# A change to a kernel

A Trainium2 kernel in raw Bass. Each change is traced through the code before it is run; then its result is given, and at the end why.

## The inputs

From the reference program:

~~~python
D_MODEL = 1024
BATCH = 1
SEQ = 512
DEPTH = 1
CHUNK = 64
SB_BLOCK = 128
SB_HEADS = 8
SB_HEAD_DIM = 64
SB_WIDTH = SB_HEADS * SB_HEAD_DIM
RET_HEADS = 8
RET_QK_DIM = 64
RET_V_DIM = 128
RET_QK_WIDTH = RET_HEADS * RET_QK_DIM
RET_V_WIDTH = RET_HEADS * RET_V_DIM
IN_COLS = 3 * SB_WIDTH + 2 * RET_QK_WIDTH + 2 * RET_V_WIDTH
N_BRANCHES = 2
ROPE_BASE = 10000.0
N_GROUPS = 4
EXPERTS_PER_GROUP = 4
N_EXPERTS = N_GROUPS * EXPERTS_PER_GROUP
TOP_K_IN_GROUP = 2
D_FF_EXPERT = 512
EPS = 1e-6
HEAD_DIM = 64
MIX_WIDTH = D_MODEL
N_HEADS_A = (MIX_WIDTH // 2) // HEAD_DIM
N_HEADS_B = (MIX_WIDTH // 2) // HEAD_DIM
D_NOPE = HEAD_DIM
D_ROPE = HEAD_DIM // 2
KV_RANK = 2 * HEAD_DIM
V_DIM = HEAD_DIM
IDX_HEADS = 8
IDX_DIM = HEAD_DIM
TOPK_MAX = 256
Q_BLOCK = 128
DILATED_PATTERNS = ((128, 1), (512, 4), (2048, 16))
CROSS_HEADS = 4
CROSS_HEAD_DIM = D_MODEL // CROSS_HEADS
MEM_TOKENS = 256
D_FF = 4 * D_MODEL
ROPE_THETA = 10000.0
NORM_EPS = 1e-6
_drawn_inputs = setup_inputs
def setup_inputs(seed=0):
    out = dict(first_inputs(seed))
    for name, value in second_inputs(seed + 1).items():
        if name != "x":
            out[name + "_2"] = value
    return out
def setup_inputs(seed=0):
    import zlib
    import numpy as np
    out = dict(_drawn_inputs(seed))
    spreads = {}
    factors = {'b_gate': 3.686,
     'ret_norm_g': 3.066,
     'b_group_router': 3.861,
     'b_expert_router': 4.508,
     'norm_mix_g_2': 3.004,
     'kv_norm_g_2': 8.0,
     'norm_cross_g_2': 8.0,
     'norm_mem_g_2': 8.0,
     'norm_mlp_g_2': 9.664,
     'norm_final_g_2': 7.425}
    for name, (base, spread) in spreads.items():
        noise = np.random.default_rng([zlib.crc32(name.encode()), seed]).standard_normal(out[name].shape)
        drawn = base * np.exp(spread * noise) if base else spread * noise
        out[name] = __import__('jax').numpy.asarray(drawn.astype(out[name].dtype))
    for name, factor in factors.items():
        out[name] = (out[name] * factor).astype(out[name].dtype)
    return out
~~~

## The kernel

This version passes the check below. Parts that the changes do not touch are left out, as marked.

~~~python
import numpy as np
import concourse.bass as bass
from concourse import mybir
F32 = mybir.dt.float32
FR = mybir.dt.float32r
I32 = mybir.dt.int32
U32 = mybir.dt.uint32
ACT = mybir.ActivationFunctionType
ALU = mybir.AluOpType
AX = mybir.AxisListType
P = 128
D = 1024
S = 512
KT = D // P
TB = S // P
HEADS = 8
# ... lines 17 to 21 left out
MEM = 256
# ... lines 23 to 41 left out
LAYERS = [("sb_q", 2), ("sb_k", 2), ("sb_v", 2), ("gate_sb", 4), ("sb_out", 2),
          ("ret_q", 2), ("ret_k", 2), ("ret_v", 4), ("ret_g", 4), ("gate_ret", 4), ("ret_out", 4), ("out", 4),
          ("q_idx", 2), ("k_idx", 1), ("ckv_wi", 1), ("q_nope", 2), ("q_rope", 2), ("k_rope", 1),
          ("q_b", 2), ("k_b", 2), ("v_b", 2), ("out2", 4), ("k_mem", 4), ("v_mem", 4), ("q_cross", 4),
# ... lines 46 to 57 left out
def build(nc, d, stop=None):
# ... lines 59 to 68 left out
    x_hi = at("x_hi", 48, [P, KT, S], FR)
    x_lo = at("x_lo", 64, [P, KT, S], FR)
# ... lines 71 to 77 left out
    before = at("before", 130, [P, P])
# ... lines 79 to 110 left out
        pool.tensor_tensor(w_lo[c % RING][:, :], raw[c % RING][:, :], w_hi[c % RING][:, :].bitcast(F32),
                           ALU.subtract).then_inc(lo_ready, 1)
    def loop(eng, n, body):
        if n == 1:
            body(0)
        else:
            with eng.Fori(0, n) as i:
                body(i)
    def turns(name):
        n = N_OF[name]
        return (n // 2, 2) if n % 2 == 0 else (1, 1)
    def per_chunk(name):
        return TILES_OF.get(name, 2 * N_OF[name]) // N_OF[name]
    def dense_sync(sp, name):
        n, k = turns(name)
        c0 = FIRST_CHUNK[name]
        loop(sp, n, lambda i: [load_chunk(sp, c0 + 4 + b, i) for b in range(k)])
    def dense_pool(pool, name, after=None):
        n, k = turns(name)
        c0 = FIRST_CHUNK[name]
        def body(i):
            for b in range(k):
                if after:
                    after(pool, i, b)
                split_lo(pool, c0 + 2 + b, i)
        loop(pool, n, body)
    def dense_act(act, name, evac=None):
        n, k = turns(name)
        c0, t0, per = FIRST_CHUNK[name], FIRST_TILE[name], per_chunk(name)
        def body(i):
            for b in range(k):
                for m in range(per if evac else 0):
                    j = per * b + m
                    act.wait_ge(tile_done, t0 + 1 + j + k * per * i)
                    act.wait_ge(consts_landed, N_CONSTS)
                    evac(act, i, j, (t0 + j) % 4)
                split_hi(act, c0 + 2 + b, t0 + per * (b + 1), i, k * per * i)
        loop(act, n, body)
    def dense_vector(dve, name, evac):
        n, k = turns(name)
        t0, per = FIRST_TILE[name], per_chunk(name)
        assert n == 1 or (k * per) % 4 == 0
        def body(i):
            for j in range(k * per):
                evac(dve, i, j, (t0 + j) % 4)
        loop(dve, n, body)
    def three_pass(pe, out, lh, ll, rh, rl, first, last):
# ... lines 158 to 164 stand in the diff
            pe.wait_ge(bank_free, t0 + 4)
        def body(i):
            for b in range(k):
                slot = (c0 + b) % RING
                wh = w_hi[slot][:, :].rearrange("p (m k n) -> p m k n", k=kts, n=P)
                wl = w_lo[slot][:, :].rearrange("p (m k n) -> p m k n", k=kts, n=P)
                pe.wait_ge(lo_ready, c0 + b + 1 + k * i)
                for m in range(per):
                    j = per * b + m
# ... lines 174 to 179 stand in the diff
                                            kt == 0, kt == kts - 1)
                        else:
                            mm = three_pass(pe, psum[:, bank, 0:n_tok], wh[:, m, kt, :], wl[:, m, kt, :],
                                            ah[:, kt, 0:n_tok], al[:, kt, 0:n_tok], kt == 0, kt == kts - 1)
                    mm.then_inc(tile_done, 1)
        if between:
            body(0)
            between()
            body(1)
        else:
            loop(pe, n, body)
    n_squared, n_added, n_summed, n_rooted, n_inverted, n_scaled, n_high, n_low = (
        sem("norm_" + x) for x in ("squared", "added", "summed", "rooted", "inverted", "scaled", "high", "low"))
    norms = {"all": 0, "split": 0}
    class Norm:
        def __init__(self, tag, x, gain, temps_kb, n_tok=S, hi=None, lo=None, out=None, bank=0):
            self.x, self.gain, self.n, self.hi, self.lo, self.out, self.bank = x, gain, n_tok, hi, lo, out, bank
            self.u, self.s = norms["all"], KT * norms["split"]
            norms["all"] += 1
            norms["split"] += hi is not None
            self.sq = [at(f"{tag}_sq{b}", temps_kb + 2 * b, [P, n_tok]) for b in range(2)]
            self.sum = at(f"{tag}_sum", temps_kb + 4, [P, n_tok])
            self.rms = at(f"{tag}_rms", temps_kb + 6, [P, n_tok])
            self.rstd = at(f"{tag}_rstd", temps_kb + 8, [P, n_tok])
            self.y = [at(f"{tag}_y{b}", temps_kb + 10 + 2 * b, [P, n_tok]) for b in range(3)] if hi is not None else None
        def wait_scaled(self, eng, n):
            eng.wait_ge(n_scaled, KT * self.u + n)
        def wait_split(self, eng, n=KT):
            eng.wait_ge(n_low, self.s + n)
        def act(self, act, arrived):
            sq0, add0 = KT * self.u, (KT - 1) * self.u
            for kt in range(KT):
                arrived(act, kt)
                if kt >= 2:
                    act.wait_ge(n_added, add0 + kt - 1)
                act.activation(self.sq[kt % 2][:, :], self.x[:, kt, :], ACT.Square).then_inc(n_squared, 1)
            act.wait_ge(n_summed, self.u + 1)
            act.activation(self.rms[:, :], psum[:, self.bank, 0:self.n], ACT.Sqrt, scale=1.0 / D, bias=col("eps"))\
               .then_inc(n_rooted, 1)
            if self.hi is not None:
                for kt in range(KT):
                    act.wait_ge(n_scaled, sq0 + kt + 1)
                    act.activation(self.hi[:, kt, :], self.y[kt % 3][:, :], ACT.Copy).then_inc(n_high, 1)
        def vector(self, dve, arrived):
            sq0, add0 = KT * self.u, (KT - 1) * self.u
            arrived(dve, KT - 1)
            for kt in range(1, KT):
# ... lines 227 to 236 left out
            def low(kt):
                dve.wait_ge(n_high, self.s + kt + 1)
                dve.tensor_tensor(self.lo[:, kt, :], self.y[kt % 3][:, :], self.hi[:, kt, :].bitcast(F32),
                                  ALU.subtract).then_inc(n_low, 1)
            for kt in range(KT):
# ... lines 242 to 246 left out
                if self.hi is not None and kt >= 1:
                    low(kt - 1)
            if self.hi is not None:
                low(KT - 1)
        def pe(self, pe):
            pe.wait_ge(n_added, (KT - 1) * (self.u + 1))
            pe.matmul(psum[:, self.bank, 0:self.n], ones[:, :], self.sum[:, :], start=True, stop=True)\
              .then_inc(n_summed, 1)
# ... lines 255 to 260 left out
    sb_q = at("sb_q", 144, [P, 4, S])
    sb_k = at("sb_k", 152, [P, 4, S])
    sb_v = at("sb_v", 160, [P, TB, S])
    x_landed = [sem(f"x_landed{g}") for g in range(4)]
    norm1 = Norm("norm1", res, "mix", 170, hi=x_hi, lo=x_lo)
    CONSTS = [("ident", ident), ("neg_tri", neg_tri), ("before", before), ("cos64", cos64), ("sin64", sin64),
              ("cos32", cos32), ("sin32", sin32), ("cols", cols)]
    N_CONSTS = 16 * len(CONSTS)
    fills = sem("fills")
    with nc.Block() as block:
        @block.sync
        def _(sp):
            for g in range(4):
                sp.dma_start(res[:, 2 * g:2 * g + 2, :], d["x"][:, 2 * g:2 * g + 2, :]).then_inc(x_landed[g], 16)
            for name, tile in CONSTS:
                sp.dma_start(tile[:, :], d[name]).then_inc(consts_landed, 16)
            for c in range(4):
                load_chunk(sp, c)
            for name in ("sb_q", "sb_k", "sb_v"):
                dense_sync(sp, name)
        @block.gpsimd
        def _(pool):
            pool.memset(ones[:, :], 1.0).then_inc(fills, 1)
            pool.memset(neg_ones[:, :], -1.0).then_inc(fills, 1)
            for c in range(RING):
                split_lo(pool, c)
            for name in ("sb_q", "sb_k", "sb_v"):
                dense_pool(pool, name)
        @block.vector
        def _(dve):
            dve.wait_ge(consts_landed, N_CONSTS)
            norm1.vector(dve, lambda e, kt: [e.wait_ge(x_landed[g], 16) for g in range(4)])
        @block.scalar
        def _(act):
            act.wait_ge(consts_landed, N_CONSTS)
            act.sem_inc(bank_free, 4)
            norm1.act(act, lambda e, kt: e.wait_ge(x_landed[kt // 2], 16))
            for c in range(RING):
                split_hi(act, c, 0)
            dense_act(act, "sb_q", lambda e, i, j, bank: e.activation(
                sb_q[:, j, :], psum[:, bank, :], ACT.Copy, scale=HD ** -0.5).then_inc(bank_free, 1))
            dense_act(act, "sb_k", lambda e, i, j, bank: e.activation(
                sb_k[:, j, :], psum[:, bank, :], ACT.Copy).then_inc(bank_free, 1))
            dense_act(act, "sb_v", lambda e, i, j, bank: e.activation(
                sb_v[:, j % 4, 256 * (j // 4):256 * (j // 4) + 256], psum[:, bank, 0:256], ACT.Copy)
                .then_inc(bank_free, 1))
        @block.tensor
# ... lines 308 to 315 stand in the diff
    zw = [at(f"sb_weight{b}", 178 + 5 * b, [P, SPAN]) for b in range(2)]
    Z = [flat[:, 1536 * b:1536 * b + SPAN] for b in range(2)]
    z_done, a_done, e_done, ln_done, l_done, lm_done, c_done, w_done, wm_done, y_done, y_high, y_low = (
        sem("sb_" + n) for n in ("scores", "abs", "exp", "ln", "softplus", "masked", "logs", "weights",
                                 "weights_masked", "values", "high", "low"))
    def span(j):
        n = S - P * j
        return SEG[n], n
    with nc.Block() as block:
        @block.tensor
        def _(pe):
            pe.wait_ge(bank_free, FIRST_TILE["gate_sb"] + 4)
            def scores(h):
                r = HD * (h % 2)
                if h >= 2:
                    pe.wait_ge(w_done, h - 1)
                for j in range(TB):
                    o, n = span(j)
                    mm = pe.matmul(Z[h % 2][:, o:o + n], sb_k[r:r + HD, h // 2, j * P:(j + 1) * P],
                                   sb_q[r:r + HD, h // 2, j * P:S], start=(j != 3), stop=True, skip_group_check=True)
                mm.then_inc(z_done, 1)
            def logs(h):
                pe.wait_ge(lm_done, h + 1)
                for j in range(TB):
                    o, n = span(j)
                    mm = pe.matmul(Z[h % 2][:, o:o + n], neg_tri[:, :], za[h % 2][:, o:o + n],
                                   start=False, stop=True, skip_group_check=True)
                    for j2 in range(j + 1, TB):
                        o2, n2 = span(j2)
                        mm = pe.matmul(Z[h % 2][:, o + n - n2:o + n], neg_ones[:, :], za[h % 2][:, o2:o2 + n2],
                                       start=False, stop=True, skip_group_check=True)
                mm.then_inc(c_done, 1)
            def values(h):
                r = HD * (h % 2)
                pe.wait_ge(wm_done, h + 1)
                if h >= 4:
                    pe.wait_ge(y_low, (h - 4) // 2 + 1)
                for j in range(TB):
                    o, n = span(j)
                    mm = pe.matmul(psum[r:r + HD, 6 + h // 2 % 2, S - n:S], sb_v[:, j, h * HD:(h + 1) * HD],
                                   zw[h % 2][:, o:o + n], start=(j == 0), stop=(j == TB - 1), skip_group_check=True)
                mm.then_inc(y_done, 1)
            scores(0)
            for h in range(HEADS):
                if h + 1 < HEADS:
                    scores(h + 1)
                logs(h)
# ... lines 363 to 366 left out
        def _(dve):
# ... lines 368 to 371 left out
            def low(p):
                dve.wait_ge(y_high, p + 1)
                dve.tensor_tensor(y_lo[:, p, :], psum[:, 6 + p % 2, :], y_hi[:, p, :].bitcast(F32), ALU.subtract)\
                   .then_inc(y_low, 1)
            for h in range(HEADS):
                softplus(h)
                if h >= 3 and h % 2 == 1:
                    low(h // 2 - 1)
            low(3)
        @block.scalar
        def _(act):
# ... lines 383 to 396 left out
            def high(p):
                act.wait_ge(y_done, 2 * p + 2)
                act.activation(y_hi[:, p, :], psum[:, 6 + p % 2, :], ACT.Copy).then_inc(y_high, 1)
            log1p(0)
            for h in range(HEADS):
# ... lines 402 to 404 left out
                if h >= 3 and h % 2 == 1:
                    high(h // 2 - 1)
            high(3)
# ... lines 408 to 454 left out
    with nc.Block() as block:
# ... lines 456 to 485 left out
        def _(pe):
            dense_pe(pe, "gate_sb", x_hi, x_lo)
            dense_pe(pe, "sb_out", y_hi, y_lo, kts=4)
            dense_pe(pe, "ret_q", x_hi, x_lo)
            dense_pe(pe, "ret_k", x_hi, x_lo)
            dense_pe(pe, "ret_v", x_hi, x_lo, token_major=True)
# ... lines 492 to 501 left out
    with nc.Block() as block:
# ... lines 503 to 543 left out
        def _(dve):
# ... lines 545 to 553 left out
            def norm(h):
# ... lines 555 to 559 left out
            for h in range(HEADS):
                decayed(h)
                if h >= 2:
                    norm(h - 2)
            norm(HEADS - 2)
            norm(HEADS - 1)
# ... lines 566 to 584 left out
    g_mul, g_hi, g_lo, m_add, m_hi, m_lo = (
        sem("mix_" + n) for n in ("gated", "gated_high", "gated_low", "sum", "high", "low"))
    norm2 = Norm("norm2", res, "ffn", 176, out=at("hn", 144, [P, KT, S]))
    hn = norm2.out
    with nc.Block() as block:
# ... lines 590 to 599 left out
        def _(act):
            t0, c0 = FIRST_TILE["ret_g"], FIRST_CHUNK["ret_g"]
            def high(t):
                act.wait_ge(g_mul, t + 1)
                act.activation(y_hi[:, t, :], g_tmp[t % 4][:, :], ACT.Copy).then_inc(g_hi, 1)
            for t in range(KT):
# ... lines 606 to 611 left out
                if t >= 1:
                    high(t - 1)
            high(KT - 1)
# ... lines 615 to 618 left out
            for t in range(KT):
                act.wait_ge(m_add, t + 1)
                act.activation(x_hi[:, t, :], mix[:, t, :], ACT.Copy).then_inc(m_hi, 1)
# ... lines 622 to 626 left out
        def _(dve):
# ... lines 628 to 640 left out
            def mix_low(t):
                dve.wait_ge(m_hi, t + 1)
                dve.tensor_tensor(x_lo[:, t, :], mix[:, t, :], x_hi[:, t, :].bitcast(F32), ALU.subtract).then_inc(m_lo, 1)
# ... lines 644 to 661 left out
        def _(pe):
            dense_pe(pe, "ret_g", x_hi, x_lo)
            dense_pe(pe, "gate_ret", x_hi, x_lo, drain=False)
            pe.wait_ge(g_lo, KT)
            dense_pe(pe, "ret_out", y_hi, y_lo)
            pe.wait_ge(m_lo, KT)
            dense_pe(pe, "out", x_hi, x_lo)
# ... lines 669 to 997 left out
    norm3 = Norm("norm3", res, "mix2", 154, hi=x_hi, lo=x_lo, bank=5)
# ... lines 999 to 1069 left out
    with nc.Block() as block:
# ... lines 1071 to 1189 left out
        def _(pe):
            dense_pe(pe, "q_idx", x_hi, x_lo)
            dense_pe(pe, "k_idx", x_hi, x_lo)
# ... lines 1193 to 1197 left out
            for kt in range(KT):
                mm = three_pass(pe, psum[:, t0 % 4, :], wh[:, 0, kt, :], wl[:, 0, kt, :], x_hi[:, kt, :], x_lo[:, kt, :],
                                kt == 0, kt == KT - 1)
            mm.then_inc(tile_done, 1)
            for q in range(TB):
                for kt in range(KT):
                    tok = slice(q * P, (q + 1) * P)
                    out = psum[:, (t0 + 1) % 4, q * HEADS:(q + 1) * HEADS]
                    pe.matmul(out, x_hi[:, kt, tok], wh[:, 1, kt, 0:HEADS], start=(q == 0 and kt == 0), stop=False,
                              skip_group_check=True)
                    pe.matmul(out, x_hi[:, kt, tok], wl[:, 1, kt, 0:HEADS], start=False, stop=False,
                              skip_group_check=True)
                    mm = pe.matmul(out, x_lo[:, kt, tok], wh[:, 1, kt, 0:HEADS], start=False, stop=(kt == KT - 1),
# ... lines 1211 to 1224 left out
            dense_pe(pe, "q_nope", x_hi, x_lo)
# ... lines 1226 to 1240 left out
            for name in ("q_rope", "k_rope", "q_b", "k_b"):
                dense_pe(pe, name, x_hi, x_lo)
            dense_pe(pe, "v_b", x_hi, x_lo, token_major=True)
    if stop == "proj":
        return dump(nc, d, sem, [(q_lat, 0, 8)])
    A_HEADS = 2 * HEADS
# ... lines 1247 to 1256 left out
    with nc.Block() as block:
# ... lines 1258 to 1262 left out
        def _(pe):
# ... lines 1264 to 1268 left out
                    o = SEG[n]
                    out, q = Z[h % 2][:, o:o + n], slice(qt * P, (qt + 1) * P)
                    if h < HEADS:
                        r = 32 * (h % 4)
                        parts = [(q_lat[:, h, q], c_kv[:, 0:n]), (q_r[r:r + 32, h // 4, q], k_r[r:r + 32, 0:n])]
                    else:
                        r, g = 32 * (h % 4), 2 * (h % HEADS // 4)
                        parts = [(q_b[r:r + 32, g + half, q], k_b[r:r + 32, g + half, 0:n]) for half in range(2)]
                    for k, (lhs, rhs) in enumerate(parts):
                        mm = pe.matmul(out, lhs, rhs, start=(k == 0 and qt != 0), stop=(k == 1), skip_group_check=True)
                mm.then_inc(s_done, 1)
            def transposes(h):
                pe.wait_ge(s_norm, h + 1)
                for j in range(TB):
                    o, n = span(j)
                    for qt in range(j, TB):
                        src = SEG[P * (qt + 1)] + P * j
                        dst = o + P * (qt - j)
                        mm = pe.transpose(Z[h % 2][:, dst:dst + P], score[h % 2][:, src:src + P], ident[:, :])
                mm.then_inc(t_done, 1)
            def values(h):
                r = HD * (h % 2)
                pe.wait_ge(t_read, h + 1)
                if h < HEADS:
                    if h >= 1:
                        pe.wait_ge(ol_read, h)
                    out = psum[:, 6, :]
                else:
                    out = psum[r:r + HD, 7, :]
                    if h % 2 == 0:
                        pe.wait_ge(av_low, h // 2)
                for j in range(TB):
                    o, n = span(j)
                    lhs = c_tok[:, j, :] if h < HEADS else v_b[:, j, (h % HEADS) * HD:(h % HEADS + 1) * HD]
                    mm = pe.matmul(out[:, S - n:S], lhs, prob_t[h % 2][:, o:o + n], start=(j == 0), stop=(j == TB - 1),
                                   skip_group_check=True)
                mm.then_inc(ol_done if h < HEADS else av_done, 1)
            def from_latents(h):
                r = HD * (h % 2)
                pe.wait_ge(ol_read, h + 1)
                if h % 2 == 0 and h >= 2:
                    pe.wait_ge(av_low, h // 2)
                pe.matmul(psum[r:r + HD, 7, :], w_uv[:, h, :], o_lat[h % 2][:, :], start=True, stop=True)\
                  .then_inc(av_done, 1)
            pe.wait_ge(bank_free, FIRST_TILE["out2"] + 4)
            pe.wait_ge(a_in, 32)
            scores(0)
# ... lines 1316 to 1327 stand in the diff
                dve.wait_ge(av_high, p + 1)
                dve.tensor_tensor(y_lo[:, p, :], psum[:, 7, :], y_hi[:, p, :].bitcast(F32), ALU.subtract)\
                   .then_inc(av_low, 1)
            def softmax(h):
                b = h % 2
                scale = (HD + 32) ** -0.5 if h < HEADS else HD ** -0.5
                dve.wait_ge(s_done, h + 1)
                if h >= 2:
                    dve.wait_ge(t_done, h - 1)
                if h == HEADS:
                    dve.wait_ge(a_in, 32)
                link(dve, dve.tensor_tensor(score[b][:, :], Z[b], (bias if h < HEADS else dil_bias)[:, :], ALU.add))
                for qt in range(TB):
                    n = P * (qt + 1)
                    ins = dve.tensor_reduce(smax[b][:, qt:qt + 1], score[b][:, SEG[n]:SEG[n] + n], AX.X, ALU.max)
                link(dve, ins)
                dve.tensor_scalar(snmax[b][:, :], smax[b][:, :], -scale, None, ALU.mult).then_inc(s_read, 1)
            def normalise(h):
                b = h % 2
                dve.wait_ge(s_exp, h + 1)
                link(dve, dve.reciprocal(sinv[b][:, :], ssum[b][:, :]))
                for qt in range(TB):
                    n = P * (qt + 1)
                    ins = dve.tensor_scalar(score[b][:, SEG[n]:SEG[n] + n], score[b][:, SEG[n]:SEG[n] + n],
                                            sinv[b][:, qt:qt + 1], None, ALU.mult)
# ... lines 1353 to 1363 stand in the diff
            def high(p):
                act.wait_ge(av_done, 2 * p + 2)
                act.activation(y_hi[:, p, :], psum[:, 7, :], ACT.Copy).then_inc(av_high, 1)
            def exp(h):
                b = h % 2
                scale = (HD + 32) ** -0.5 if h < HEADS else HD ** -0.5
                act.wait_ge(s_read, h + 1)
                for qt in range(TB):
                    n = P * (qt + 1)
                    ins = act.activation(score[b][:, SEG[n]:SEG[n] + n], score[b][:, SEG[n]:SEG[n] + n], ACT.Exp,
                                         bias=snmax[b][:, qt:qt + 1], scale=scale, accum_out=ssum[b][:, qt:qt + 1])
                ins.then_inc(s_exp, 1)
            def copy_t(h):
                act.wait_ge(t_done, h + 1)
                if h >= 2:
                    act.wait_ge(ol_done, min(h - 1, HEADS))
                if h - 2 >= HEADS:
                    act.wait_ge(av_done, h - 1)
                act.activation(prob_t[h % 2][:, :], Z[h % 2], ACT.Copy).then_inc(t_read, 1)
            def copy_latents(h):
                act.wait_ge(ol_done, h + 1)
                if h >= 2:
                    act.wait_ge(av_done, h - 1)
# ... lines 1387 to 1399 stand in the diff
    m_high = at("mem_hi", 144, [P, KT, MEM], FR)
    m_low = at("mem_lo", 152, [P, KT, MEM], FR)
    mem = at("mem", 176, [P, KT, MEM])
    norm_mem = Norm("norm_mem", mem, "mem", 184, n_tok=MEM, hi=m_high, lo=m_low, bank=5)
    norm_cross = Norm("norm_cross", res, "cross", 160, hi=x_hi, lo=x_lo, bank=4)
    norm_mlp = Norm("norm_mlp", res, "mlp", 160, hi=x_hi, lo=x_lo, bank=4)
    qc = at("q_cross", 160, [P, KT, S])
    kc = at("k_cross", 176, [P, KT, MEM])
    vc = at("v_cross", 184, [P, MEM // P, D])
    cs = [at(f"cross_score{b}", 144 + 4 * b, [P, TB, MEM]) for b in range(2)]
    ct = [at(f"cross_prob_t{b}", 152 + 4 * b, [P, MEM // P, S]) for b in range(2)]
    cmx, cnm, csm, cin = ([at(f"{n}{b}", 192 + (4 * i + b) / 32, [P, TB]) for b in range(2)]
                          for i, n in enumerate(("cmax", "cnmax", "csum", "cinv")))
    mem_landed, cs_done, cs_max, cs_exp, cs_norm, ct_done2, ct_read2, cv_done, cv_high, cv_low = (
        sem("cross_" + n) for n in ("mem", "scores", "max", "exp", "normed", "probs_t", "probs_t_read", "values",
                                    "values_high", "values_low"))
    def add_residual(dve, name):
        t0 = FIRST_TILE[name]
        for t in range(KT):
            dve.wait_ge(tile_done, t0 + t + 1)
            dve.tensor_tensor(res[:, t, :], res[:, t, :], psum[:, (t0 + t) % 4, :], ALU.add).then_inc(bank_free, 1)
    with nc.Block() as block:
        names = ("out2", "k_mem", "v_mem", "q_cross", "o_cross")
        @block.sync
        def _(sp):
            sp.dma_start(mem[:, :, :], d["mem"]).then_inc(mem_landed, 16)
            for name in names:
                dense_sync(sp, name)
        @block.gpsimd
        def _(pool):
            for name in names:
                dense_pool(pool, name)
        @block.scalar
        def _(act):
            norm_mem.act(act, lambda e, kt: e.wait_ge(mem_landed, 16))
            dense_act(act, "out2")
            norm_cross.act(act, lambda e, kt: e.wait_ge(bank_free, FIRST_TILE["out2"] + kt + 5))
            dense_act(act, "k_mem", lambda e, i, j, bank: e.activation(
                kc[:, bass.ds(4 * i + j, 1), :], psum[:, bank:bank + 1, 0:MEM], ACT.Copy).then_inc(bank_free, 1))
            dense_act(act, "v_mem", lambda e, i, j, bank: e.activation(
                vc[:, j % 2, bass.ds(512 * i + 256 * (j // 2), 256)], psum[:, bank, 0:256], ACT.Copy)
                .then_inc(bank_free, 1))
            dense_act(act, "q_cross", lambda e, i, j, bank: e.activation(
                qc[:, bass.ds(4 * i + j, 1), :], psum[:, bank:bank + 1, :], ACT.Copy).then_inc(bank_free, 1))
            def exp(h):
                act.wait_ge(cs_max, h + 1)
                for q in range(TB):
# ... lines 1447 to 1450 left out
            def copy_t(h):
                act.wait_ge(ct_done2, h + 1)
                if h >= 2:
                    act.wait_ge(cv_done, 2 * (h - 1))
                act.activation(ct[h % 2][:, :, :].rearrange("p m n -> p (m n)"), flat[:, 2048:3072], ACT.Copy)\
                   .then_inc(ct_read2, 1)
            def high(t):
                act.wait_ge(cv_done, t + 1)
                act.activation(y_hi[:, t, :], psum[:, 6 + t % 2, :], ACT.Copy).then_inc(cv_high, 1)
            exp(0)
            for h in range(CH_HEADS):
                if h + 1 < CH_HEADS:
                    exp(h + 1)
                copy_t(h)
                high(2 * h)
                high(2 * h + 1)
            dense_act(act, "o_cross")
            norm_mlp.act(act, lambda e, kt: e.wait_ge(bank_free, FIRST_TILE["o_cross"] + kt + 5))
        @block.vector
        def _(dve):
            norm_mem.vector(dve, lambda e, kt: None)
            add_residual(dve, "out2")
            dve.wait_ge(bank_free, FIRST_TILE["out2"] + KT + 4)
            norm_cross.vector(dve, lambda e, kt: None)
            def top(h):
                b = h % 2
                dve.wait_ge(cs_done, h + 1)
                link(dve, dve.tensor_reduce(cmx[b][:, :], flat[:, 1024 * b:1024 * b + 1024]
                                            .rearrange("p (q n) -> p q n", n=MEM), AX.X, ALU.max))
                dve.tensor_scalar(cnm[b][:, :], cmx[b][:, :], -CH_DIM ** -0.5, None, ALU.mult).then_inc(cs_max, 1)
            def normalise(h):
                b = h % 2
                dve.wait_ge(cs_exp, h + 1)
                link(dve, dve.reciprocal(cin[b][:, :], csm[b][:, :]))
                dve.tensor_tensor(cs[b][:, :, :], cs[b][:, :, :], wide(cin[b][:, :], [P, TB, MEM], 2), ALU.mult)\
                   .then_inc(cs_norm, 1)
            def low(t):
                dve.wait_ge(cv_high, t + 1)
                dve.tensor_tensor(y_lo[:, t, :], psum[:, 6 + t % 2, :], y_hi[:, t, :].bitcast(F32), ALU.subtract)\
                   .then_inc(cv_low, 1)
            top(0)
            for h in range(CH_HEADS):
                if h + 1 < CH_HEADS:
                    top(h + 1)
                normalise(h)
                if h >= 1:
                    low(2 * h - 2)
                    low(2 * h - 1)
            low(KT - 2)
            low(KT - 1)
            add_residual(dve, "o_cross")
            dve.wait_ge(bank_free, FIRST_TILE["o_cross"] + KT + 4)
            norm_mlp.vector(dve, lambda e, kt: None)
# ... lines 1504 to 1514 stand in the diff
                if h >= 2:
                    pe.wait_ge(cs_exp, h - 1)
                for q in range(TB):
                    for half in range(2):
                        mm = pe.matmul(flat[:, 1024 * b + 256 * q:1024 * b + 256 * (q + 1)],
                                       qc[:, 2 * h + half, q * P:(q + 1) * P], kc[:, 2 * h + half, :],
                                       start=(half == 0 and q % 2 == 0), stop=(half == 1), skip_group_check=True)
                mm.then_inc(cs_done, 1)
            def transposes(h):
                pe.wait_ge(cs_norm, h + 1)
                if h >= 1:
                    pe.wait_ge(ct_read2, h)
                for m in range(MEM // P):
                    for q in range(TB):
                        mm = pe.transpose(psum[:, 4 + m, q * P:(q + 1) * P], cs[h % 2][:, q, m * P:(m + 1) * P], ident[:, :])
                mm.then_inc(ct_done2, 1)
            def values(h):
                pe.wait_ge(ct_read2, h + 1)
                for half in range(2):
                    if h >= 1:
                        pe.wait_ge(cv_low, 2 * h - 1 + half)
                    for m in range(MEM // P):
                        o = CH_DIM * h + P * half
                        mm = pe.matmul(psum[:, 6 + half, :], vc[:, m, o:o + P], ct[h % 2][:, m, :], start=(m == 0),
                                       stop=(m == 1))
                    mm.then_inc(cv_done, 1)
            scores(0)
            for h in range(CH_HEADS):
                if h + 1 < CH_HEADS:
                    scores(h + 1)
                transposes(h)
                values(h)
            pe.wait_ge(cv_low, KT)
            dense_pe(pe, "o_cross", y_hi, y_lo)
            norm_mlp.pe(pe)
    if stop == "cross":
        return dump(nc, d, sem, [(res, 0, 8)])
    G = 4
    f_hi = [y_hi, at("f_hi", 144, [P, KT, S], FR)]
    f_lo = [y_lo, at("f_lo", 160, [P, KT, S], FR)]
    f_relu = [at(f"f_relu{b}", 176 + 2 * b, [P, S]) for b in range(4)]
    f_sq = [at(f"f_sq{b}", 196 + 2 * b, [P, S]) for b in range(2)]
    norm_end2 = Norm("norm_end2", res, "final", 184, out=res, bank=4)
    f_squared, f_high, f_low, stored = sem("mlp_squared"), sem("mlp_high"), sem("mlp_low"), sem("stored")
    ORDER = [n for n, _ in LAYERS[-2 * G:]]
    LAST = ORDER[-1]
    with nc.Block() as block:
# ... lines 1562 to 1570 left out
        def _(pool):
            for name in ORDER[:-1]:
                dense_pool(pool, name)
            for b in range(RING):
                split_lo(pool, FIRST_CHUNK[LAST] + 2 + b)
        @block.scalar
        def _(act):
            for name in ORDER:
                t0, c0, g = FIRST_TILE[name], FIRST_CHUNK[name], int(name[-1])
                if name[:2] == "up":
                    for t in range(KT):
                        act.wait_ge(tile_done, t0 + t + 1)
                        if KT * g + t >= 4:
                            act.wait_ge(f_squared, KT * g + t - 3)
                        act.activation(f_relu[t % 4][:, :], psum[:, (t0 + t) % 4, :], ACT.Relu).then_inc(bank_free, 1)
                        act.wait_ge(bank_free, t0 + t + 5)
                        act.activation(f_hi[g % 2][:, t, :], f_relu[t % 4][:, :], ACT.Square).then_inc(f_high, 1)
                        if t % 2 == 1:
                            split_hi(act, c0 + 2 + t // 2, t0 + t + 1)
                elif name != LAST:
                    dense_act(act, name)
                else:
                    for b in range(RING):
                        split_hi(act, c0 + 2 + b, t0 + 2 * (b + 1))
            norm_end2.act(act, lambda e, kt: e.wait_ge(bank_free, FIRST_TILE[LAST] + kt + 5))
        @block.vector
        def _(dve):
            def low(g, t):
                dve.wait_ge(f_high, KT * g + t + 1)
                dve.wait_ge(f_squared, KT * g + t + 1)
                dve.tensor_tensor(f_lo[g % 2][:, t, :], f_sq[t % 2][:, :], f_hi[g % 2][:, t, :].bitcast(F32),
                                  ALU.subtract).then_inc(f_low, 1)
            for name in ORDER:
                t0, g = FIRST_TILE[name], int(name[-1])
                if name[:2] == "up":
                    for t in range(KT):
                        dve.wait_ge(bank_free, t0 + t + 5)
                        if KT * g + t >= 2:
                            dve.wait_ge(f_low, KT * g + t - 1)
                        dve.tensor_tensor(f_sq[t % 2][:, :], f_relu[t % 4][:, :], f_relu[t % 4][:, :], ALU.mult)\
                           .then_inc(f_squared, 1)
                        if t >= 1:
                            low(g, t - 1)
                    low(g, KT - 1)
                else:
                    add_residual(dve, name)
            dve.wait_ge(bank_free, FIRST_TILE[LAST] + KT + 4)
# ... lines 1618 to 1624 stand in the diff
                    dense_pe(pe, name, x_hi, x_lo)
                else:
                    pe.wait_ge(f_low, KT * (g + 1))
                    dense_pe(pe, name, f_hi[g % 2], f_lo[g % 2])
            norm_end2.pe(pe)
def dump(nc, d, sem, what):
    s = sem("dumped")
    with nc.Block() as block:
        @block.sync
        def _(sp):
            for i, (t, o, n) in enumerate(what):
                ap = t[:, 0:n, :]
                sp.dma_start(d["out"][:, o:o + n, :], ap if t.dtype == F32 else ap.bitcast(F32)).then_inc(s, 16)
            sp.wait_ge(s, 16 * len(what))
def _chunks(w, kts=KT):
    k, n = w.shape
    per = CHUNK_COLS // (kts * P)
    w = w.reshape(kts, P, n // (per * P), per, P)
    return np.ascontiguousarray(w.transpose(2, 1, 3, 0, 4)).reshape(-1, P, CHUNK_COLS)
def _halves(width, heads, first):
    c = np.arange(width * heads).reshape(heads, 2, width // 2) + first * width
    return [c[:, 0].ravel(), c[:, 1].ravel()]
def _pad(w, n):
    return np.concatenate([w, np.zeros((w.shape[0], n - w.shape[1]), w.dtype)], axis=1)
def _cols(g):
    return np.asarray(g).reshape(-1, P).T
def _layout(v):
    a = {k: np.asarray(x) for k, x in v.items()}
    w_in, w_in2 = a["w_in"][0], a["w_in_2"][0]
    rope_half = [np.concatenate(_halves(HD, 4, 0)), np.concatenate(_halves(HD, 4, 4))]
    rh = np.concatenate(rope_half)
    o = np.cumsum([0, 512, 512, 512, 512, 512, 1024, 1024])
    wg, wd, wu = a["w_gate"][0], a["w_down_2"][0], a["w_up_2"][0]
    o2 = np.cumsum([0, 512, 256, 128, 32, 512, 64, 8, 512, 512, 512])
    r = np.arange(256).reshape(8, 32)
    swapped = np.concatenate([r[:, 16:], r[:, :16]], axis=1)
    qr = np.concatenate([r[:4].ravel(), swapped[:4].ravel(), r[4:].ravel(), swapped[4:].ravel()])
    kr = np.concatenate([np.tile(r[0], 4), np.tile(swapped[0], 4)])
    ki = np.concatenate([np.tile(np.arange(32), 4), np.tile(np.arange(32, 64), 4)])
    wkv = a["w_kv_cross_2"][0]
    parts = {
        "sb_q": w_in[:, o[0]:o[1]], "sb_k": w_in[:, o[1]:o[2]], "sb_v": w_in[:, o[2]:o[3]],
        "gate_sb": wg[:, :D], "sb_out": a["w_sb_out"][0],
        "ret_q": w_in[:, o[3] + rh], "ret_k": w_in[:, o[4] + rh], "ret_v": w_in[:, o[5]:o[6]],
        "ret_g": w_in[:, o[6]:o[7]], "gate_ret": wg[:, D:], "ret_out": a["w_ret_out"][0], "out": a["w_out"][0],
        "q_nope": w_in2[:, o2[0]:o2[1]], "q_rope": w_in2[:, o2[1] + qr], "k_rope": w_in2[:, o2[3] + kr],
        "ckv_wi": _pad(np.concatenate([w_in2[:, o2[2]:o2[3]], w_in2[:, o2[6]:o2[7]]], axis=1), 256),
        "q_idx": w_in2[:, o2[4] + rh], "k_idx": w_in2[:, o2[5] + ki],
        "q_b": w_in2[:, o2[7] + rh], "k_b": w_in2[:, o2[8] + rh], "v_b": w_in2[:, o2[9]:o2[10]],
        "out2": a["w_out_2"][0], "q_cross": a["w_q_cross_2"][0], "k_mem": wkv[:, :D], "v_mem": wkv[:, D:],
# ... lines 1675 to 1715 left out
    return {
        "x": np.ascontiguousarray(a["x"][0].T.reshape(KT, P, S).transpose(1, 0, 2)),
        "mem": np.ascontiguousarray(a["mem_2"][0].T.reshape(KT, P, MEM).transpose(1, 0, 2)),
# ... lines 1719 to 1747 left out
~~~

## The check

Each version is built for the chip and then run in the instruction-level simulator with its race detector on. The run must end, and the outputs must be finite and agree with the reference within bounds. A version can fail by a data race, a semaphore race, a deadlock, NaN or inf, wrong values, a read of memory that it has not written, or a refusal by the build. The simulator fills memory that was never written with NaN and refuses most reads of bytes that still belong to an earlier tile.

## Change 1, to the kernel above

~~~diff
--- before.py
+++ after.py
@@ -158,7 +158,8 @@
         pe.matmul(out, lh, rh, start=first, stop=False)
         pe.matmul(out, lh, rl, start=False, stop=False)
         return pe.matmul(out, ll, rh, start=False, stop=last)
-    def dense_pe(pe, name, ah, al, n_tok=S, kts=KT, token_major=False, drain=True, between=None):
+    def dense_pe(pe, name, ah, al, n_tok=S, kts=KT, token_major=False, drain=True, between=None,
+                 norm=None):
         n, k = turns(name)
         c0, t0, per = FIRST_CHUNK[name], FIRST_TILE[name], per_chunk(name)
         if drain and t0:
@@ -174,6 +175,8 @@
                     bank = (t0 + j) % 4
                     pe.wait_ge(bank_free, t0 + j + 1 + k * per * i)
                     for kt in range(kts):
+                        if norm and j == 0:
+                            norm.wait_split(pe, kt + 1)
                         if token_major:
                             mm = three_pass(pe, psum[:, bank, 0:2 * P], ah[:, kt, m * P:(m + 1) * P],
                                             al[:, kt, m * P:(m + 1) * P], wh[:, :, kt, :], wl[:, :, kt, :],
@@ -308,8 +311,7 @@
         def _(pe):
             pe.wait_ge(fills, 2)
             norm1.pe(pe)
-            norm1.wait_split(pe)
-            dense_pe(pe, "sb_q", x_hi, x_lo, drain=False)
+            dense_pe(pe, "sb_q", x_hi, x_lo, drain=False, norm=norm1)
             dense_pe(pe, "sb_k", x_hi, x_lo, drain=False)
             dense_pe(pe, "sb_v", x_hi, x_lo, token_major=True, drain=False)
     za = [at(f"sb_log{b}", 168 + 5 * b, [P, SPAN]) for b in range(2)]
@@ -1316,12 +1318,12 @@
             for h in range(A_HEADS + 1):
                 if h + 1 < A_HEADS:
                     scores(h + 1)
+                if h < A_HEADS:
+                    transposes(h)
+                if 2 <= h <= HEADS + 1:
+                    from_latents(h - 2)
                 if h >= 1:
                     values(h - 1)
-                if h < A_HEADS:
-                    transposes(h)
-                if 1 <= h <= HEADS:
-                    from_latents(h - 1)
         @block.vector
         def _(dve):
             def low(p):
@@ -1353,11 +1355,13 @@
                 ins.then_inc(s_norm, 1)
             softmax(0)
             for h in range(A_HEADS):
-                if h >= 3 and h % 2 == 1:
+                if h >= HEADS + 3 and h % 2 == 1:
                     low(h // 2 - 1)
                 normalise(h)
                 if h + 1 < A_HEADS:
                     softmax(h + 1)
+                if 3 <= h < HEADS + 3 and h % 2 == 1:
+                    low(h // 2 - 1)
             low(A_HEADS // 2 - 1)
         @block.scalar
         def _(act):
@@ -1387,13 +1391,15 @@
                 act.activation(o_lat[h % 2][:, :], psum[:, 6, :], ACT.Copy).then_inc(ol_read, 1)
             exp(0)
             for h in range(A_HEADS):
-                if h >= 3 and h % 2 == 1:
+                if h >= HEADS + 3 and h % 2 == 1:
                     high(h // 2 - 1)
+                copy_t(h)
                 if 1 <= h <= HEADS:
                     copy_latents(h - 1)
-                copy_t(h)
                 if h + 1 < A_HEADS:
                     exp(h + 1)
+                if 3 <= h < HEADS + 3 and h % 2 == 1:
+                    high(h // 2 - 1)
             high(A_HEADS // 2 - 1)
     if stop == "att":
         return dump(nc, d, sem, [(y_hi, 0, 8)])
@@ -1504,11 +1510,9 @@
         @block.tensor
         def _(pe):
             dense_pe(pe, "out2", y_hi, y_lo, between=lambda: norm_mem.pe(pe))
-            norm_mem.wait_split(pe)
-            dense_pe(pe, "k_mem", m_high, m_low, n_tok=MEM, between=lambda: norm_cross.pe(pe))
+            dense_pe(pe, "k_mem", m_high, m_low, n_tok=MEM, norm=norm_mem, between=lambda: norm_cross.pe(pe))
             dense_pe(pe, "v_mem", m_high, m_low, token_major=True)
-            norm_cross.wait_split(pe)
-            dense_pe(pe, "q_cross", x_hi, x_lo)
+            dense_pe(pe, "q_cross", x_hi, x_lo, norm=norm_cross)
             pe.wait_ge(bank_free, FIRST_TILE["o_cross"] + 4)
             def scores(h):
                 b = h % 2
@@ -1618,7 +1622,6 @@
             norm_end2.vector(dve, lambda e, kt: None)
         @block.tensor
         def _(pe):
-            norm_mlp.wait_split(pe)
             for name in ORDER:
                 g = int(name[-1])
                 if name[:2] == "up":
~~~

### Trace

1. The hunks in order.
 - `dense_pe` gains `norm`; when it is given and `j == 0`, PE waits `n_low` for `kt + 1` before each kt.
 - First block: `norm1.wait_split(pe)` is replaced by `norm=norm1` on sb_q (x_hi, x_lo, PSUM banks 0..3).
 - Attention PE: the order becomes scores(h+1), transposes(h), from_latents(h-2), values(h-1); banks 0..5 (Z), 6, 7.
 - Attention DVE: low(0..3) move after softmax.
 - Attention ACT: copy_t goes before copy_latents; high(0..3) move after exp.
 - Cross block: k_mem and q_cross take `norm=` in place of full waits.
 - MLP block: `norm_mlp.wait_split(pe)` is removed.

2. Does the partial wait order both halves? `low(kt)` waits `n_high` at `self.s + kt + 1` before writing lo[kt] and incrementing `n_low`. So `n_low >= s + kt + 1` covers hi[kt] and lo[kt], the exact slices read at that kt. DVE alone raises `n_low` in the printed lines, in norm order. Tile j=0 takes kt=0..7 with waits s+1..s+8; the last equals the old KT wait. Tiles j>=1 follow on the PE queue.

3. norm1 sums into bank 0, and sb_q tile 0 also uses bank 0. Can PE overwrite it before the Sqrt reads it? PE first waits n_low>=1, which needs n_high>=1, and ACT issues that only after its own Sqrt and after n_scaled>=1. The scaled value derives from `rms`, so Sqrt is complete; the intermediate DVE lines are left out, but are unchanged. PE holds no increment that the rest of norm1 needs, since n_summed is already done. The weight splits on ACT follow norm1.act, so PE cannot block them.

4. Cross block buffers. qc occupies 160 KiB to 176 KiB, over the norm_cross temporaries (160..176, y at 170..176). Could ACT evacuate q_cross tile 0 into qc while DVE still reads y? `tile_done` is raised by the last matmul, kt=7, which followed `n_low >= s+8`. All lows are then complete. For k_mem, drain waits bank_free at t0+4; DVE frees out2 only after norm_mem.vector, so m_high/m_low are already whole. k_mem's body(1), after `between`, repeats constant waits that are already met. q_cross inside Fori does the same on its second trip.

5. Attention deadlock, first trips. The wait lines of scores are left out; its slot in the loop is unchanged.
 - PE: s0; h0: s1,t0; h1: s2,t1,v0; h2: s3,t2,f0,v1; h3: s4,t3,f1,v2; h4: s5,t4,f2,v3.
 - ACT: e0; c0,e1; c1,L0,e2; c2,L1,e3; c3,L2,e4,high0; c4,L3,e5.
 - DVE: sm0; n0,sm1; n1,sm2; n2,sm3; n3,sm4,low0; n4,sm5.
 - L0 needs ol_done 1 (v0), which needs c0: met. f0 needs ol_read 1 (L0): met. v1 needs t_read 2 (c1) and ol_read 1: met. c2 needs ol_done 1: met. L1 needs v1: met.
 - high0 needs av_done 2, f1 at h3, which needs L1; t3 before it needs n3, which precedes low0. f2 needs av_low 1, and low0 needs only high0. No cycle.

6. Middle and switch from latents.
 - h5: PE s6,t5,f3,v4; ACT c5,L4,e6,high1; high1 needs av_done 4 (f3), L4 needs ol_done 5 (v4) and av_done 3 (f2). Met.
 - h8: f6 needs av_low 3 (low2 at DVE h7, after f5). L7 needs v7 and av_done 6.
 - h9: PE s10,t9,f7,v8. v8 needs t_read 9 (c8) and av_low 4. high3 needs av_done 8, which f7 supplies before v8; ACT reaches it after c9 and e10, which need t9 and sm10, both ahead of v8. Met.
 - c10 waits av_done 9: increments run f0..f7, then v8, so 9 does mean v8, the last reader of prob_t[0].

7. Last trips. h11: high4 needs av_done 10 (v9, PE h10); low4 precedes n11; v10 needs av_low 5. h15: high6 needs 14 (v13), c15 needs t15, which precedes v14. At the end high7 needs 16 (v15), which needs c15. The loops finish.

8. Attention data. Bank 6: values(h) waits ol_read h before overwriting. Bank 7: even f(h) and even values wait av_low h//2, so high and low of the pair are over; this prevents the bank access the Trainium skill's PSUM page calls a collision. o_lat[h%2]: L(h) waits av_done h-1, and only f's have counted by L7. prob_t: c(h) waits values(h-2). score[b]: softmax(h) waits t_done h-1, so moving copy_latents behind copy_t loosens none of these.

9. MLP. Line `dense_pe(pe, name, x_hi, x_lo)` for the up layers lies outside the hunk and receives no `norm`. What then orders norm_mlp's lows, at the end of the cross block, before up_0? Its drain wait, bank_free t0+4, precedes the norm's scaling, so it does not.
 The only candidate is the boundary between `nc.Block()`s. In the printed passing code, attention ends with DVE `low(7)` writing y_lo[:,7]; PE waits av_low only up to 7 (at values(14)), and the next block begins with `dense_pe(pe, "out2", y_hi, y_lo, ...)`, whose waits on bank_free and lo_ready do not carry av_low 8. Likewise sb's PE waits y_low at most 2, while sb_out in the next block (`kts=4`) reads slices 0..3 of y_lo with no printed wait on it. These reads are race-free only if leaving a block joins the engines with their work complete. norm_mlp.act and norm_mlp.vector both lie in the cross block, so that same join puts all eight lows before up_0. The removed wait is therefore redundant.

10. No new operand, tile or address is introduced. The riskiest access is up_0's read of x_hi/x_lo without its wait; the block end that already covers low(7) before out2 closes it. The next, f7/v8 on bank 7, is closed by `pe.wait_ge(av_low, h // 2)`. The residual doubt is the hidden wait in scores. The forecast is a pass.

Verdict before the run: it passes the check (chance of passing: 88 in 100).

### Result

The version passed the check.

## Why change 1 passed

A near version deadlocked:

~~~text
DeadlockException: Deadlock detected!
simulate(): machine quiescent with 47 timeline(s) still parked — deadlock:
  core 0 I-6778: parked on SemWait { wait: SyncWait { sync_type: semaphore, id: 234, ant_name: Some("att_values_low"), wait_mode: sem_ge_imm, wait_value: Some(4), wait_reg: None }, receive_overhead_ns: 29 }
  core 0 I-7121: parked on SemWait { wait: SyncWait { sync_type: semaphore, id: 233, ant_name: Some("att_values_high"), wait_mode: sem_ge_imm, wait_value: Some(4), wait_reg: None }, receive_overhead_ns: 7 }
[cut]
~~~

From that version to this one:

~~~diff
--- before.py
+++ after.py
@@ -1321,8 +1321,8 @@
                 if h < A_HEADS:
                     transposes(h)
+                if 2 <= h <= HEADS + 1:
+                    from_latents(h - 2)
                 if h >= 1:
                     values(h - 1)
-                if 2 <= h <= HEADS + 1:
-                    from_latents(h - 2)
         @block.vector
         def _(dve):
~~~

The tightest place is PE's trip h = 9, where work on the latent heads meets the first head of the other kind on bank 7. `values(8)` waits `pe.wait_ge(av_low, h // 2)`, that is 4. The fourth `low` waits `av_high` 4, the fourth `high` waits `av_done` 8, and the eighth `av_done` comes from `from_latents(7)`. The line that keeps this right is `from_latents(h - 2)`, guarded by `2 <= h <= HEADS + 1` and placed ahead of `values(h - 1)`. `from_latents(7)` itself needs `ol_read` 8, which ACT raises in its own trip 8 after `values(7)`, and that is already issued.

The near version differs only in that order. PE reaches `values(8)` first and stays there while `from_latents(7)` is queued behind it. The message agrees: one wait on `att_values_low` for 4 and one on `att_values_high` for 4. The first is likely PE in `values(8)` and the second likely DVE in `low(3)`. ACT, likely in `high(3)` on `av_done` 8, would be among the lines cut. The deciding rule comes from the code: a queue that waits cannot reach the increment behind it.

The dropped `wait_split` lines also hold: tile 0 waits slice by slice, and the MLP block follows the block holding `norm_mlp`.

The trace in hindsight. The forecast was right. Step 6 decided it: it found that `high(3)` needs `av_done` 8, "which f7 supplies before v8", which is exactly the order the near version breaks. The recounts of `av_done` 9 for `copy_t(10)`, 14 for `high(6)` and 16 for `high(7)` agree with the code.

Step 3 leaned on DVE norm lines that are left out, and step 5 on the unprinted wait in attention's `scores`. Step 9 inferred from `y_lo` reads in the passing code that leaving a block joins the engines. The pass settles these three doubts for the simulator only; on a chip they are not run.

To carry over. When producer and consumer calls are reordered on one engine's queue, follow each wait through the other engines back to its increment, above all on the trip where one kind of head gives way to another. Check that no increment stands later on the waiting queue.
